# A change to a kernel

A Trainium2 kernel in Tile. Each change is traced through the code before it is run; then its result is given, and at the end why.

## The inputs

From the reference program:

~~~python
D_MODEL = 1024
BATCH = 1
SEQ = 2048
DEPTH = 1
D_INNER = D_MODEL
HEAD_DIM = 64
N_HEADS = D_INNER // HEAD_DIM
N_MIXERS = 2
GRID_W = 64
NA_ROWS = 8
NA_COLS = 16
NA_QBLOCK = 16
NA_KBLOCK = NA_QBLOCK + NA_COLS
DIL_PAIRS = ((128, 1), (512, 4), (2048, 16))
N_DIL_GROUPS = len(DIL_PAIRS)
RMS_EPS = 1e-6
NEG_INF = -1e30
kernel_name = "hybrid_natten_dilated_encoder"
_drawn_inputs = setup_inputs
def setup_inputs(seed: int = 0) -> dict:
    key = jax.random.key(seed)
    ks = jax.random.split(key, 10)
    f32 = jnp.float32
    n_in_a = 4 * D_INNER
    n_in_b = (3 * N_DIL_GROUPS + 1) * D_INNER
    return {
        "x": jax.random.normal(ks[0], (BATCH, SEQ, D_MODEL), f32),
        "norm_0": 1.0 + 0.02 * jax.random.normal(ks[1], (D_MODEL,), f32),
        "w_in_0": jax.random.normal(ks[2], (D_MODEL, n_in_a), f32) * D_MODEL ** -0.5,
        "rpb_0": 0.02 * jax.random.normal(ks[3], (N_HEADS, 2 * NA_ROWS - 1, 2 * NA_COLS - 1), f32),
        "w_out_0": jax.random.normal(ks[4], (D_INNER, D_MODEL), f32) * D_INNER ** -0.5,
        "norm_1": 1.0 + 0.02 * jax.random.normal(ks[5], (D_MODEL,), f32),
        "w_in_1": jax.random.normal(ks[6], (D_MODEL, n_in_b), f32) * D_MODEL ** -0.5,
        "w_out_1": jax.random.normal(ks[7], (D_INNER, D_MODEL), f32) * D_INNER ** -0.5,
        "norm_f": 1.0 + 0.02 * jax.random.normal(ks[8], (D_MODEL,), f32),
    }
def setup_inputs(seed=0):
    import zlib
    import numpy as np
    out = dict(_drawn_inputs(seed))
    spreads = {}
    factors = {'norm_0': 8.0, 'rpb_0': 24.106, 'norm_f': 8.985}
    for name, (base, spread) in spreads.items():
        noise = np.random.default_rng([zlib.crc32(name.encode()), seed]).standard_normal(out[name].shape)
        drawn = base * np.exp(spread * noise) if base else spread * noise
        out[name] = __import__('jax').numpy.asarray(drawn.astype(out[name].dtype))
    for name, factor in factors.items():
        out[name] = (out[name] * factor).astype(out[name].dtype)
    return out
~~~

## The kernel

This version passes the check below.

~~~python
from contextlib import ExitStack
import numpy as np
import concourse.bass as bass
import concourse.tile as tile
from concourse import mybir
from concourse._compat import with_exitstack
from concourse.masks import make_identity
F32 = mybir.dt.float32
F32R = mybir.dt.float32r
BF16 = mybir.dt.bfloat16
AF = mybir.ActivationFunctionType
OP = mybir.AluOpType
PSUM = bass.MemoryType.PSUM
DRAM = bass.MemoryType.DRAM
S, D, H, HD = 2048, 1024, 16, 64
ROWS, GW, KH, KW = 32, 64, 8, 16
NK = D // 128
NU = 4 * D // 256
NP = H // 2
RPB_ROWS, RPB_W = 26, 32
EPS = 1e-6
NEG = -1e30
KEY_ROWS = [(0, 11), (4, 19), (12, 27), (20, 32)]
KEY_COLS = [(0, 24), (8, 40), (24, 56), (40, 64)]
ROW_TYPE = [0, 1, 1, 2]
COL_TYPE = [0, 1, 1, 2]
TYPE_ROWS = [(0, 11), (-4, 11), (-4, 8)]
TYPE_COLS = [(0, 24), (-8, 24), (-8, 16)]
MASK_N = [[(u1 - u0) * (v1 - v0) for v0, v1 in TYPE_COLS] for u0, u1 in TYPE_ROWS]
MASK_ALL = sum(sum(n) for n in MASK_N)
def mask_table():
    out = []
    for t, (u0, u1) in enumerate(TYPE_ROWS):
        T = (0, 1, 3)[t]
        for c, (v0, v1) in enumerate(TYPE_COLS):
            C = (0, 1, 3)[c]
            qr = T * 8 + np.arange(8)[:, None, None, None]
            qc = C * 16 + np.arange(16)[None, :, None, None]
            kr = T * 8 + np.arange(u0, u1)[None, None, :, None]
            kc = C * 16 + np.arange(v0, v1)[None, None, None, :]
            rs = np.clip(qr - KH // 2, 0, ROWS - KH)
            cs = np.clip(qc - KW // 2, 0, GW - KW)
            ok = (kr >= rs) & (kr < rs + KH) & (kc >= cs) & (kc < cs + KW)
            out.append(np.where(ok, 0.0, NEG).astype(np.float32).reshape(128, -1))
    return np.concatenate(out, axis=1)
def blocks(T):
    r0, r1 = KEY_ROWS[T]
    out = []
    for g in range(r0 // 4, (r1 + 3) // 4):
        halves = [h for h in range(2) if abs(2 * T + h - g) <= 1]
        out.append((g, 4 * g - r0, min(4, r1 - 4 * g), halves[0] * 64, len(halves) * 64))
    return out
def rstd(nc, y, total, m, t):
    nc.vector.tensor_scalar(m, total, 1.0 / D, EPS, op0=OP.mult, op1=OP.add)
    nc.scalar.activation(t, m, AF.Sqrt)
    nc.vector.reciprocal(t, t)
    nc.vector.tensor_tensor(y, t, t, OP.mult)
    nc.vector.tensor_tensor(y, y, m, OP.mult)
    nc.vector.tensor_scalar(y, y, -0.5, 1.5, op0=OP.mult, op1=OP.add)
    nc.vector.tensor_tensor(y, y, t, OP.mult)
@with_exitstack
def build(ctx, tc, x, xt, wg, rpb, w_out, n0, nf, masks, out):
    nc = tc.nc
    ctx.enter_context(tc.manual_schedule())
    dram = ctx.enter_context(tc.tile_pool(name="dram", bufs=1, space=DRAM))
    q_hi = [dram.tile([128, S], F32, name=f"q_hi{p}") for p in range(NP)]
    q_lo = [dram.tile([128, S], F32, name=f"q_lo{p}") for p in range(NP)]
    k_hi = [dram.tile([128, S], F32, name=f"k_hi{p}") for p in range(NP)]
    k_lo = [dram.tile([128, S], F32, name=f"k_lo{p}") for p in range(NP)]
    sgd = [dram.tile([128, S], F32, name=f"sgd{p}") for p in range(NP)]
    vd = [dram.tile([2, 4, GW, 8, 128], F32, name=f"vd{u}") for u in range(4)]
    eb = dram.tile([128, H, 480], F32, name="eb")
    one = ctx.enter_context(tc.tile_pool(name="one", bufs=1))
    wide = ctx.enter_context(tc.tile_pool(name="wide", bufs=16))
    slim = ctx.enter_context(tc.tile_pool(name="slim", bufs=36))
    tiny = ctx.enter_context(tc.tile_pool(name="tiny", bufs=4))
    banks = ctx.enter_context(tc.tile_pool(name="banks", bufs=8, space=PSUM))
    def big(shape, dt, name):
        return wide.tile(shape, dt, name=name, tag="wide")
    def row(n, dt, name):
        return slim.tile([128, n], dt, name=name, tag="slim")
    def bank(n, name):
        return banks.tile([128, n], F32, name=name, tag="bank")
    ident = one.tile([128, 128], F32, name="ident")
    make_identity(nc, ident)
    ones = one.tile([128, 128], F32, name="ones")
    nc.vector.memset(ones, 1.0)
    mk = one.tile([128, MASK_ALL], BF16, name="mk")
    rt = one.tile([128, 16], F32, name="rt")
    g0 = one.tile([128, NK], F32, name="g0")
    nc.sync.dma_start(g0, n0)
    def spread_bias(r):
        for c in range(16):
            nc.sync.dma_start(eb[r * 16 + c],
                              bass.AP(tensor=rpb.tensor, offset=rpb.offset + (8 - r) * RPB_W + 7 - c + RPB_W,
                                      ap=[[RPB_ROWS * RPB_W, H], [1, 480]]))
    def load_masks():
        for o in range(0, MASK_ALL, 512):
            n = min(512, MASK_ALL - o)
            t = row(n, F32, "mraw")
            nc.sync.dma_start(t, masks[:, o:o + n])
            nc.scalar.activation(mk[:, o:o + n], t, AF.Copy)
    hh, hl = {}, {}
    rb = [None] * 4
    raws, wh, wl, acc = {}, {}, {}, {}
    lo_engine = [nc.vector]
    def load_x(k, c):
        t = row(512, F32, "xraw")
        nc.sync.dma_start(t, xt[k * 128:(k + 1) * 128, c * 512:(c + 1) * 512])
        raws["x", k, c] = t
    def load_w(u, j):
        t = row(512, F32, "wraw")
        nc.sync.dma_start(t.rearrange("p (k c) -> p k c", c=256), wg[u, :, 2 * j:2 * j + 2, :])
        raws["w", u, j] = t
    def split_w(u, j):
        if j == 0:
            wh[u] = big([128, NK, 256], F32R, "wh")
            wl[u] = big([128, NK, 256], F32R, "wl")
        t = raws.pop(("w", u, j)).rearrange("p (k c) -> p k c", c=256)
        s = slice(2 * j, 2 * j + 2)
        nc.scalar.activation(wh[u][:, s], t, AF.Copy)
        lo_engine[0].tensor_tensor(wl[u][:, s], t, wh[u][:, s].bitcast(F32), OP.subtract)
    def split_x(k, c):
        t = raws["x", k, c]
        if c == 0:
            hh[k, c] = row(512, F32R, "hh")
            hl[k, c] = row(512, F32R, "hl")
        elif k % 4 == 0:
            a, b = big([128, 4, 512], F32R, "hhw"), big([128, 4, 512], F32R, "hlw")
            for i in range(4):
                hh[k + i, c], hl[k + i, c] = a[:, i], b[:, i]
        if c and k % 2:
            nc.vector.tensor_scalar(hh[k, c], t, g0[:, k:k + 1], None, op0=OP.mult)
        else:
            nc.scalar.activation(hh[k, c], t, AF.Copy, scale=g0[:, k:k + 1])
        nc.vector.scalar_tensor_tensor(hl[k, c], t, g0[:, k:k + 1], hh[k, c].bitcast(F32),
                                       op0=OP.mult, op1=OP.subtract)
        if c:
            square(k, c)
    def square(k, c):
        t = raws.pop(("x", k, c))
        if k == 0:
            acc[c] = row(512, F32, "acc")
            nc.scalar.activation(acc[c], t, AF.Square)
        else:
            sq = row(512, F32, "sq")
            nc.scalar.activation(sq, t, AF.Square)
            nc.gpsimd.tensor_tensor(acc[c], acc[c], sq, OP.add)
    def stats(c):
        p = bank(16, "prt")
        for i in range(4):
            nc.tensor.matmul(p[:, i:i + 1], acc[c][:, i * 128:(i + 1) * 128], ones[:, :1], start=True, stop=True)
        m = tiny.tile([128, 4], F32, name="m")
        t = tiny.tile([128, 4], F32, name="t")
        rstd(nc, rt[:, 4 * c:4 * c + 4], p[:, :4], m, t)
        dg = row(512, F32, "dg")
        for i in range(4):
            nc.gpsimd.tensor_scalar(dg[:, i * 128:(i + 1) * 128], ident, rt[:, 4 * c + i:4 * c + i + 1], 1.0,
                                    op0=OP.mult, op1=OP.mult)
        return dg
    def spread_rstd(c, dg):
        p = bank(512, "prb")
        nc.tensor.matmul(p, ones, dg, start=True, stop=True)
        rb[c] = row(512, F32, "rb")
        nc.scalar.activation(rb[c], p, AF.Copy)
    def tiled(t):
        return t.rearrange("p (r C c) -> p C r c", r=8, c=16)
    def blocked(t):
        return t.rearrange("p (C r c) -> p C r c", r=8, c=16)
    def group(u, a, c):
        p = bank(512, "pp")
        cols = slice(a * 128, a * 128 + 128)
        order = (lambda t: t) if u // 4 == 1 else tiled
        for k in range(NK):
            nc.tensor.matmul(p, wh[u][:, k, cols], order(hh[k, c]), start=(k == 0), stop=False)
        for k in range(NK):
            nc.tensor.matmul(p, wh[u][:, k, cols], order(hl[k, c]), start=False, stop=False)
            nc.tensor.matmul(p, wl[u][:, k, cols], order(hh[k, c]), start=False, stop=(k == NK - 1))
        return p
    def first_groups(u):
        ps = [bank(512, "pp") for _ in range(2)]
        for k in range(NK):
            for a, p in enumerate(ps):
                w = slice(a * 128, a * 128 + 128)
                nc.tensor.matmul(p, wh[u][:, k, w], tiled(hh[k, 0]), start=(k == 0), stop=False)
                nc.tensor.matmul(p, wh[u][:, k, w], tiled(hl[k, 0]), start=False, stop=False)
                nc.tensor.matmul(p, wl[u][:, k, w], tiled(hh[k, 0]), start=False, stop=(k == NK - 1))
        return ps
    def evac(u, a, c, p):
        kind, hp = divmod(u, 4)
        hp = 2 * hp + a
        s = slice(c * 512, c * 512 + 512)
        tmp = row(512, F32, "tmp")
        if kind == 1:
            nc.vector.tensor_tensor(tmp, p, rb[c], OP.mult)
        else:
            nc.vector.tensor_tensor(blocked(tmp), blocked(p), tiled(rb[c]), OP.mult)
        if kind == 3:
            sg = row(512, F32, "sg")
            nc.scalar.activation(sg, tmp, AF.Silu)
            nc.sync.dma_start(sgd[hp][:, s], sg)
            return
        hi = row(512, F32R, "hi")
        lo = row(512, F32R, "lo")
        if kind == 0:
            nc.scalar.activation(hi, tmp, AF.Copy, scale=HD ** -0.5)
            nc.vector.scalar_tensor_tensor(lo, tmp, HD ** -0.5, hi.bitcast(F32), op0=OP.mult, op1=OP.subtract)
        else:
            nc.scalar.activation(hi, tmp, AF.Copy)
            nc.gpsimd.tensor_tensor(lo, tmp, hi.bitcast(F32), OP.subtract)
        dh, dl = (q_hi, q_lo) if kind == 0 else (k_hi, k_lo)
        nc.sync.dma_start(dh[hp][:, s], hi.bitcast(F32))
        nc.sync.dma_start(dl[hp][:, s], lo.bitcast(F32))
    def group_v(u, t):
        c, o = divmod(t, 4)
        o = slice(o * 128, o * 128 + 128)
        p = bank(256, "pv")
        for k in range(NK):
            nc.tensor.matmul(p, hh[k, c][:, o], wh[u][:, k], start=(k == 0), stop=False)
            nc.tensor.matmul(p, hh[k, c][:, o], wl[u][:, k], start=False, stop=False)
            nc.tensor.matmul(p, hl[k, c][:, o], wh[u][:, k], start=False, stop=(k == NK - 1))
        v = row(256, F32, "v")
        nc.scalar.activation(v, p, AF.Copy, scale=rt[:, t:t + 1])
        dst = vd[u - 8].rearrange("h r c g d -> g (r c) h d")[t // 2, t % 2 * 128:t % 2 * 128 + 128]
        nc.sync.dma_start(dst, v.rearrange("p (h d) -> p h d", h=2))
    KT, VT, QT, EM, SG, E = {}, {}, {}, {}, {}, {}
    og = {}
    def load_k(p):
        for s in range(2):
            t = big([128, S], F32R, f"kt{s}")
            KT[p, s] = t
            a, b = slice(s * 64, s * 64 + 64), slice(64 - s * 64, 128 - s * 64)
            nc.sync.dma_start(t[a].bitcast(F32), k_hi[p][a])
            nc.sync.dma_start(t[b].bitcast(F32), k_lo[p][a])
    def load_e(p):
        for s in range(2):
            t = row(480, F32, "e")
            E[p, s] = t.rearrange("p (u v) -> p u v", v=32)
            nc.sync.dma_start(t, eb[:, 2 * p + s])
    def load_v(p):
        VT[p] = [big([128, 2, 8, 128], F32, f"vt{i}") for i in range(2)]
        src = vd[p // 2][p % 2].rearrange("r c g d -> r c (g d)")
        for C, (c0, c1) in enumerate(KEY_COLS):
            nc.sync.dma_start(VT[p][C // 2][:4 * (c1 - c0), C % 2].rearrange("p g d -> p (g d)"), src[:, c0:c1])
    def load_q(p, T):
        s = slice(T * 512, T * 512 + 512)
        t = [row(512, F32R, n) for n in ("qa", "qb", "ql")]
        QT[p, T] = t
        for i in range(2):
            src = q_hi[p][i * 64:i * 64 + 64, s]
            nc.sync.dma_start(t[i].bitcast(F32), bass.AP(tensor=src.tensor, offset=src.offset,
                                                         ap=[[0, 2]] + [list(d) for d in src.ap]))
        nc.sync.dma_start(t[2].bitcast(F32), q_lo[p][:, s])
    def load_sg(p, T):
        SG[p, T] = row(512, F32, "sgt")
        nc.sync.dma_start(SG[p, T], sgd[p][:, T * 512:T * 512 + 512])
    todo = [[], []]
    def bias(p, ty):
        def add(s, cty):
            m0 = sum(sum(n) for n in MASK_N[:ty]) + sum(MASK_N[ty][:cty])
            (u0, u1), (v0, v1) = TYPE_ROWS[ty], TYPE_COLS[cty]
            n = MASK_N[ty][cty]
            t = row(n, F32, "em")
            EM[p, ty, cty, s] = t
            sh = lambda a: a.rearrange("p (u v) -> p u v", v=v1 - v0)
            (nc.vector if ty == 1 else nc.gpsimd).tensor_tensor(
                sh(t), E[p, s][:, u0 + 4:u1 + 4, v0 + 8:v1 + 8], sh(mk[:, m0:m0 + n]), OP.add)
        for cty in range(3):
            for s in range(2):
                todo[ty == 1].append((add, s, cty))
    def drain(*n):
        for q, m in zip(todo, n):
            for _ in range(min(m, len(q))):
                f, *a = q.pop(0)
                f(*a)
    steps = [(p, T, C) for p in range(NP) for T in range(4) for C in range(4)]
    N = len(steps)
    X, PT, O, ST = {}, {}, {}, {}
    def scores(i):
        p, T, C = steps[i]
        (r0, r1), (c0, c1) = KEY_ROWS[T], KEY_COLS[C]
        n = (r1 - r0) * (c1 - c0)
        qs = slice(C * 128, C * 128 + 128)
        pst = [bank(n, f"s{s}") for s in range(2)]
        keys = [KT[p, s].rearrange("p (r c) -> p r c", c=GW)[:, r0:r1, c0:c1] for s in range(2)]
        for s in range(2):
            nc.tensor.matmul(pst[s], QT[p, T][s][:, qs], keys[s], start=True, stop=False)
        for s in range(2):
            a = slice(s * 64, s * 64 + 64)
            nc.tensor.matmul(pst[s], QT[p, T][2][a, qs], keys[s][a], start=False, stop=True)
        ST[i] = st = tiny.tile([128, 6], F32, name="st")
        X[i] = [row(n, F32, f"x{s}") for s in range(2)]
        for s in range(2):
            nc.vector.tensor_tensor_reduce(X[i][s], pst[s], EM[p, ROW_TYPE[T], COL_TYPE[C], s], -1.0, 1e38,
                                           OP.add, OP.min, st[:, s:s + 1])
        for s in range(2):
            nc.scalar.activation(X[i][s], X[i][s], AF.Exp, bias=st[:, s:s + 1], scale=-1.0,
                                 accum_out=st[:, 2 + s:3 + s])
    def normalise(i):
        st = ST.pop(i)
        nc.vector.reciprocal(st[:, 4:6], st[:, 2:4])
        for s in range(2):
            nc.gpsimd.tensor_scalar(X[i][s], X[i][s], st[:, 4 + s:5 + s], 1.0, op0=OP.mult, op1=OP.mult)
    def transposes(i):
        p, T, C = steps[i]
        w = KEY_COLS[C][1] - KEY_COLS[C][0]
        PT[i] = {}
        xs = X.pop(i)
        bl = blocks(T)
        full = [b for b in bl if b[2] == 4]
        part = [b for b in bl if b[2] < 4]
        def turn(s, pp, o, blk):
            g, lr, nr, q0, nq = blk
            nc.tensor.transpose(pp[:nr * w, o:o + nq], xs[s][q0:q0 + nq, lr * w:(lr + nr) * w],
                                ident[q0:q0 + nq, q0:q0 + nq])
        t = [row(448 if s == 0 else 320, F32, f"ptb{s}") for s in range(2)]
        if part:
            pc = bank(128, "pc")
            for s in range(2):
                turn(s, pc, 64 * s, part[0])
                PT[i][s, part[0][0]] = (t[0], 320 + 64 * s)
        for s in range(2):
            pp = bank(320, f"pt{s}")
            o = 0
            for blk in full:
                turn(s, pp, o, blk)
                PT[i][s, blk[0]] = (t[s], o)
                o += blk[4]
            if s:
                nc.scalar.activation(t[s][:4 * w, :o], pp[:4 * w, :o], AF.Copy)
            else:
                if part:
                    k = part[0][2] * w
                    nc.scalar.activation(t[0][:k, 320:448], pc[:k], AF.Copy)
                nc.vector.tensor_copy(t[s][:4 * w, :o], pp[:4 * w, :o])
    def values(i):
        p, T, C = steps[i]
        if C == 0:
            O[p, T] = bank(512, "o")
        o = O[p, T]
        bl = sorted(blocks(T), key=lambda b: -b[4])
        w = KEY_COLS[C][1] - KEY_COLS[C][0]
        pts = PT.pop(i)
        for j, (g, lr, nr, q0, nq) in enumerate(bl):
            for s in range(2):
                t, at = pts[s, g]
                nc.tensor.matmul(o[s * 64:s * 64 + 64, C * 128 + q0:C * 128 + q0 + nq],
                                 VT[p][C // 2][:nr * w, C % 2, g, s * 64:s * 64 + 64],
                                 t[:nr * w, at:at + nq],
                                 start=(j == 0), stop=(j == len(bl) - 1), skip_group_check=True)
        if C == 3:
            if T == 0:
                og[p] = big([128, S], F32, "og")
            nc.vector.tensor_tensor(og[p][:, T * 512:T * 512 + 512], o, SG[p, T], OP.mult)
    oh, ol, wo = [], {}, {}
    def load_wo(m):
        if m < 2 * NK:
            k, j = divmod(m, 2)
            wo[m] = row(512, F32, "wo")
            nc.sync.dma_start(wo[m], w_out[k * 128:(k + 1) * 128, j * 512:j * 512 + 512])
    def split_wo(m):
        if m == 0:
            oh.extend(big([128, 2, D], F32R, "oh") for _ in range(4))
            load_wo(0)
            load_wo(1)
        load_wo(m + 2)
        k, j = divmod(m, 2)
        t = wo.pop(m)
        h = oh[k // 2][:, k % 2, j * 512:j * 512 + 512]
        nc.vector.tensor_copy(h, t)
        ol[k, j] = row(512, F32R, "ol")
        nc.gpsimd.tensor_tensor(ol[k, j], t, h.bitcast(F32), OP.subtract)
    def step(i):
        m = i - (N - 12)
        if 0 <= m < 16:
            split_wo(m)
        if i < N:
            p, T, C = steps[i]
            if C == 0:
                load_sg(p, T)
                if T + 1 < 4:
                    load_q(p, T + 1)
                elif p + 1 < NP:
                    load_q(p + 1, 0)
                if T == 1 and p + 1 < NP:
                    load_k(p + 1)
                    load_v(p + 1)
            if (T, C) in ((0, 0), (1, 1)):
                bias(p, ROW_TYPE[T + 1] if T == 0 else 2)
            elif (T, C) == (2, 1) and p + 1 < NP:
                load_e(p + 1)
            elif (T, C) == (3, 0) and p + 1 < NP:
                bias(p + 1, 0)
        if 0 <= i - 3 < N:
            transposes(i - 3)
        if i < N:
            scores(i)
        if 0 <= i - 1 < N:
            normalise(i - 1)
        drain(1, 1)
        if 0 <= i - 4 < N:
            values(i - 4)
    order = [12, 13, 14, 15, 8, 9, 10, 11]
    for i in range(4):
        order += [4 + i, i]
    items = []
    for k in range(NK):
        if k % 2 == 0:
            items.append((load_w, split_w, order[0], k // 2))
        items.append((load_x, split_x, k, 0))
    items += [(load_x, split_x, k, c) for c in range(1, 4) for k in range(NK)]
    items += [(load_w, split_w, u, j) for u in order[1:] for j in range(4)]
    AHEAD = 8
    for it in items[:AHEAD]:
        it[0](*it[2:])
    done = [0]
    def consume(n):
        for _ in range(n):
            if done[0] == len(items):
                return
            it = items[done[0]]
            it[1](*it[2:])
            done[0] += 1
            if done[0] + AHEAD - 1 < len(items):
                nx = items[done[0] + AHEAD - 1]
                nx[0](*nx[2:])
    z = row(512, BF16, "z")
    nc.gpsimd.memset(z, 0.0)
    zp = bank(512, "zp")
    for _ in range(10):
        nc.tensor.matmul(zp, z[:, :128], z, start=True, stop=True)
    consume(12)
    lo_engine[0] = nc.gpsimd
    for n, u in enumerate(order):
        if n == 1:
            load_masks()
        if 2 <= n < 10:
            spread_bias(n - 2)
        last = n + 1 == len(order)
        for c in range(4):
            if n == 0:
                if c == 0:
                    pa, pb = first_groups(u)
                    for k in range(NK):
                        square(k, 0)
                    consume(8)
                else:
                    pa = group(u, 0, c)
                    dg = stats(c - 1)
                    consume(8 if c < 3 else 4)
                    pb = group(u, 1, c)
                    spread_rstd(c - 1, dg)
                    evac(u, 0, c - 1, held[0])
                    evac(u, 1, c - 1, held[1])
                held = (pa, pb)
                continue
            consume(1)
            if n == 1 and c == 0:
                pa = group(u, 0, 0)
                dg = stats(3)
                pb = group(u, 1, 0)
                spread_rstd(3, dg)
                evac(order[0], 0, 3, held[0])
                evac(order[0], 1, 3, held[1])
                evac(u, 0, 0, pa)
                evac(u, 1, 0, pb)
                continue
            if u // 4 == 2:
                for i in range(4):
                    group_v(u, 4 * c + i)
            else:
                for a in range(2):
                    evac(u, a, c, group(u, a, c))
                    if last and c == 3 and a == 0:
                        step(1)
            if last and c == 0:
                load_e(0)
                load_q(0, 0)
                load_k(0)
                bias(0, 0)
            if last and c == 1:
                load_v(0)
                drain(6, 6)
            if last and c == 2:
                step(0)
    for i in range(2, N + 4):
        step(i)
    nfb = [row(512, F32, "nfb") for _ in range(2)]
    XR, G = {}, {}
    for j in range(2):
        nc.sync.dma_start(nfb[j], bass.AP(tensor=nf.tensor, offset=nf.offset + 512 * j, ap=[[0, 128], [1, 512]]))
    def load_res(n):
        XR[n] = [row(512, F32, "xr") for _ in range(2)]
        for j in range(2):
            nc.sync.dma_start(XR[n][j], x[n * 128:n * 128 + 128, 512 * j:512 * j + 512])
    def split_og(n):
        gh = [row(512, F32R, "gh") for _ in range(2)]
        gl = [row(512, F32R, "gl") for _ in range(2)]
        G[n] = [[a[j // 4][:, (j % 4) * 128:(j % 4) * 128 + 128] for j in range(NK)] for a in (gh, gl)]
        for k in range(NK):
            src = og[k][:, n * 128:n * 128 + 128]
            nc.scalar.activation(G[n][0][k], src, AF.Copy)
            nc.vector.tensor_tensor(G[n][1][k], src, G[n][0][k].bitcast(F32), OP.subtract)
    split_og(0)
    load_res(0)
    load_res(1)
    for n in range(16):
        if n + 2 < 16:
            load_res(n + 2)
        gh, gl = G.pop(n)
        pp = [bank(512, f"po{j}") for j in range(2)]
        for j in range(2):
            js = slice(j * 512, j * 512 + 512)
            for k in range(NK):
                nc.tensor.matmul(pp[j], gh[k], oh[k // 2][:, k % 2, js], start=(k == 0), stop=False)
                nc.tensor.matmul(pp[j], gl[k], oh[k // 2][:, k % 2, js], start=False, stop=False)
            for k in range(NK):
                nc.tensor.matmul(pp[j], gh[k], ol[k, j], start=False, stop=(k == NK - 1))
        if n + 1 < 16:
            split_og(n + 1)
        xr = XR.pop(n)
        y = [row(512, F32, "y") for _ in range(2)]
        st = tiny.tile([128, 8], F32, name="st3")
        for j in range(2):
            nc.vector.tensor_tensor(y[j], pp[j], xr[j], OP.add)
            nc.scalar.activation(xr[j], y[j], AF.Square, accum_out=st[:, j:j + 1])
        nc.vector.tensor_tensor(st[:, 2:3], st[:, 0:1], st[:, 1:2], OP.add)
        rstd(nc, st[:, 3:4], st[:, 2:3], st[:, 4:5], st[:, 5:6])
        for j in range(2):
            nc.vector.scalar_tensor_tensor(y[j], y[j], st[:, 3:4], nfb[j], op0=OP.mult, op1=OP.mult)
            nc.sync.dma_start(out[n * 128:n * 128 + 128, 512 * j:512 * j + 512], y[j])
def kernel(**inputs):
    import concourse.bacc as _bacc
    from concourse.bass_utils import run_bass_kernel_spmd as _run
    x = np.asarray(inputs["x"]).reshape(S, D)
    xp = x.reshape(4, 8, 4, 16, D).transpose(0, 2, 1, 3, 4).reshape(S, D)
    pad = np.zeros((H, RPB_ROWS, RPB_W), np.asarray(inputs["rpb_0"]).dtype)
    pad[:, 6:6 + 2 * KH - 1, :2 * KW - 1] = np.asarray(inputs["rpb_0"])
    arrays = {
        "x": np.ascontiguousarray(xp),
        "xt": np.ascontiguousarray(x.T),
        "wg": np.ascontiguousarray(np.asarray(inputs["w_in_0"]).reshape(NK, 128, NU, 256).transpose(2, 1, 0, 3)),
        "rpb": pad,
        "w_out": np.ascontiguousarray(np.asarray(inputs["w_out_0"])),
        "n0": np.ascontiguousarray(np.asarray(inputs["norm_0"]).reshape(NK, 128).T),
        "nf": np.ascontiguousarray(np.asarray(inputs["norm_f"])),
        "masks": mask_table(),
    }
    nc = _bacc.Bacc("TRN2", target_bir_lowering=False, num_devices=1)
    args = [nc.dram_tensor(f"in_{n}_dram", a.shape, mybir.dt.from_np(a.dtype), kind="ExternalInput").ap()
            for n, a in arrays.items()]
    args.append(nc.dram_tensor("out_0_dram", (S, D), F32, kind="ExternalOutput").ap())
    with tile.TileContext(nc) as tc:
        build(tc, *args)
    r = _run(nc, [{f"in_{n}_dram": a for n, a in arrays.items()}], core_ids=[0])
    y = r.results[0]["out_0_dram"].reshape(4, 4, 8, 16, D).transpose(0, 2, 1, 3, 4)
    return np.ascontiguousarray(y).reshape(1, S, D)
~~~

## The check

Each version is built for the chip and then run in the instruction-level simulator with its race detector on. The run must end, and the outputs must be finite and agree with the reference within bounds. A version can fail by a data race, a semaphore race, a deadlock, NaN or inf, wrong values, a read of memory that it has not written, or a refusal by the build. The simulator fills memory that was never written with NaN and refuses most reads of bytes that still belong to an earlier tile. Tile gives a tile its slot at its first write; tiles of one tag take their slots in the order in which the code first writes them, while other ready work may be reordered; a deadlock over slots is found when the kernel is built.

## Change 1, to the kernel above

~~~diff
--- before.py
+++ after.py
@@ -135,8 +135,6 @@
             nc.scalar.activation(hh[k, c], t, AF.Copy, scale=g0[:, k:k + 1])
         nc.vector.scalar_tensor_tensor(hl[k, c], t, g0[:, k:k + 1], hh[k, c].bitcast(F32),
                                        op0=OP.mult, op1=OP.subtract)
-        if c:
-            square(k, c)
     def square(k, c):
         t = raws.pop(("x", k, c))
         if k == 0:
@@ -367,9 +365,12 @@
         k, j = divmod(m, 2)
         t = wo.pop(m)
         h = oh[k // 2][:, k % 2, j * 512:j * 512 + 512]
-        nc.vector.tensor_copy(h, t)
+        if m % 2:
+            nc.scalar.activation(h, t, AF.Copy)
+        else:
+            nc.vector.tensor_copy(h, t)
         ol[k, j] = row(512, F32R, "ol")
-        nc.gpsimd.tensor_tensor(ol[k, j], t, h.bitcast(F32), OP.subtract)
+        (nc.vector if m % 2 else nc.gpsimd).tensor_tensor(ol[k, j], t, h.bitcast(F32), OP.subtract)
     def step(i):
         m = i - (N - 12)
         if 0 <= m < 16:
@@ -413,13 +414,15 @@
     AHEAD = 8
     for it in items[:AHEAD]:
         it[0](*it[2:])
-    done = [0]
+    done, late = [0], []
     def consume(n):
         for _ in range(n):
             if done[0] == len(items):
                 return
             it = items[done[0]]
             it[1](*it[2:])
+            if late:
+                square(*late.pop(0))
             done[0] += 1
             if done[0] + AHEAD - 1 < len(items):
                 nx = items[done[0] + AHEAD - 1]
@@ -431,6 +434,10 @@
         nc.tensor.matmul(zp, z[:, :128], z, start=True, stop=True)
     consume(12)
     lo_engine[0] = nc.gpsimd
+    held = {}
+    def flush(u, c):
+        for a, p in enumerate(held.pop(c)):
+            evac(u, a, c, p)
     for n, u in enumerate(order):
         if n == 1:
             load_masks()
@@ -439,51 +446,59 @@
         last = n + 1 == len(order)
         for c in range(4):
             if n == 0:
+                late += [(k, c) for k in range(NK)]
                 if c == 0:
-                    pa, pb = first_groups(u)
-                    for k in range(NK):
-                        square(k, 0)
+                    held[0] = first_groups(u)
                     consume(8)
                 else:
                     pa = group(u, 0, c)
+                    if c > 1:
+                        spread_rstd(c - 2, dg)
+                        flush(u, c - 2)
+                    consume(8 if c < 3 else 4)
+                    held[c] = (pa, group(u, 1, c))
                     dg = stats(c - 1)
-                    consume(8 if c < 3 else 4)
-                    pb = group(u, 1, c)
-                    spread_rstd(c - 1, dg)
-                    evac(u, 0, c - 1, held[0])
-                    evac(u, 1, c - 1, held[1])
-                held = (pa, pb)
+                while c == 3 and late:
+                    square(*late.pop(0))
                 continue
             consume(1)
-            if n == 1 and c == 0:
-                pa = group(u, 0, 0)
-                dg = stats(3)
-                pb = group(u, 1, 0)
-                spread_rstd(3, dg)
-                evac(order[0], 0, 3, held[0])
-                evac(order[0], 1, 3, held[1])
-                evac(u, 0, 0, pa)
-                evac(u, 1, 0, pb)
+            if n == 1 and c < 2:
+                pa = group(u, 0, c)
+                if c == 0:
+                    spread_rstd(2, dg)
+                    flush(order[0], 2)
+                else:
+                    dg = stats(3)
+                pb = group(u, 1, c)
+                if c == 0:
+                    held[0] = (pa, pb)
+                else:
+                    spread_rstd(3, dg)
+                    flush(order[0], 3)
+                    flush(u, 0)
+                    held[1] = (pa, pb)
+                    flush(u, 1)
                 continue
+            if last and c == 0:
+                load_e(0)
+                load_q(0, 0)
+                load_k(0)
             if u // 4 == 2:
                 for i in range(4):
                     group_v(u, 4 * c + i)
             else:
                 for a in range(2):
                     evac(u, a, c, group(u, a, c))
-                    if last and c == 3 and a == 0:
-                        step(1)
+                    if last and c >= 2:
+                        step(2 * c + a - 3)
             if last and c == 0:
-                load_e(0)
-                load_q(0, 0)
-                load_k(0)
                 bias(0, 0)
+                drain(3, 0)
             if last and c == 1:
                 load_v(0)
-                drain(6, 6)
-            if last and c == 2:
+                drain(3, 0)
                 step(0)
-    for i in range(2, N + 4):
+    for i in range(5, N + 4):
         step(i)
     nfb = [row(512, F32, "nfb") for _ in range(2)]
     XR, G = {}, {}
~~~

### Trace

1. The diff, in order.
   - `split_x` drops `if c: square(k, c)`, so "slim" raws with c>0 stay live longer.
   - `split_wo` sends odd m to ScalarE (copy) and VectorE (subtract). Tiles `oh`, `ol` and `wo` are unchanged.
   - `consume` gains a `late` queue that runs one `square` per item.
   - `held` becomes a dict with `flush`. It holds PSUM "bank" tiles.
   - The n == 0 loop moves `stats`, `spread_rstd` and the evacuations later ("bank", "slim", `rt`, `rb`, `acc`).
   - The n == 1 branch covers c = 0 and 1.
   - In the last group `load_e`, `load_q` and `load_k` move before the c = 0 matmuls. The drains become (3, 0). Steps 0 to 4 run at new places, and the final loop starts at 5.

2. Is every square run before its `acc` is read? The first `consume(12)` handles 4 w and 8 x items with `late` empty.
   - At c=0, `late` holds (0..7,0). `consume(8)` splits x(k,1) and squares (k,0).
   - At c=1 it splits x(k,2) and squares (k,1), then `stats(0)` follows.
   - At c=2 it splits x(k,3) and squares (k,2), then `stats(1)`.
   - At c=3, `consume(4)` splits w of unit 13 and squares (0..3,3). `stats(2)` follows, and `while c == 3 and late` finishes (4..7,3).
   - `stats(3)` comes at n=1, c=1.

   Each `acc` has its eight contributions first, and each `raws.pop` key exists once. The item count is still 12+8+8+8+4 = 40, then 56 more over n = 1..14, which makes 96, the list's length.

3. Do `dg`, `rb` and `held` match? `dg` from stats(0) is used by `spread_rstd(0)` at c=2, stats(1) at c=3, stats(2) at n=1 c=0, and stats(3) at n=1 c=1. `flush(u,0)` follows `rb[0]`, and `flush(u,1)` follows `rb[1]`. `flush(order[0],2)` and `flush(order[0],3)` follow `rb[2]` and `rb[3]`. Keys 0 and 1 are popped before unit 13 stores them again. `rt` is read by `group_v` only from n=4. The names and reads hold.

4. PSUM has 8 banks. At n=0 c=3: held[1] 2, held[2] 2, pa 1, prb 1 = 6. At n=1 c=1, `stats(3)`: held[3] 2, held[0] 2, pa 1, prt 1 = 6. With pb and prb, after prt is read, the total is 7. Each accumulation has a bank to itself and begins with `start`; the Trainium skill's PSUM page says that flag clears the bits of the whole bank in the written quadrants, so sharing is the danger, and none appears. 7 of 8.

5. The "slim" tag has 36 slots, and this is where the longer raws bite. hh/hl for c=0 take 16 until the last unit.
   - After `consume(12)`: 16 + 8 raws c0 + 8 raws c1 = 32.
   - During c=0: acc0 is added and sq is transient, so 34 at most, ending at 33.
   - During c=1: acc1 is added, peak 35, ending at 34. stats(0) reads acc0 before `dg` is written, so 34.
   - c=2: dg is replaced by rb0, giving 16 + 8 + 8 + acc1 + rb0 = 34. `evac` kind 3 adds tmp (35) and sg (36). It fits exactly.
   - c=2 consume: acc2 is added and w raws replace the c2 raws; sq brings 36. The end is 16 + 8 c3 + 8 w + acc1 + acc2 + rb0 = 35. stats(1) trades acc1 for dg.
   - c=3: rb1 replaces dg, 35. `flush(u,1)`: tmp is 36, sg would be 37.

6. Does sg at c=3 wait for ever? The Silu on ScalarE needs a slot, and tmp cannot free before it. The squares of c3 need `acc[3]`, which is first written after sg, so those raws do not free.

   acc2 is different. Its squares ran in c=2, and its last reader is `nc.tensor.matmul(p[:, i:i + 1], acc[c]...)` in stats(2), on TensorE. Before that, TensorE has `group(u, 1, 3)`, which needs hh/hl of c=3 (split at c=2), wh[12] and one bank.

   Banks then: held[1] has at most 2, held[2] 2, pa 1, pb 1, prt 1 = 7, and prb was needed only until rb1. Even with prb counted that is 8. None of this TensorE work waits on Silu, so acc2 is released and sg gets its slot. `split_w(13, 0)` writes only "wide" (14 in use, 2 wanted). The second tmp and sg then reuse those of the first. This is a stall, not a cycle.

7. After that: consume's first item frees a w raw, then acc3 and a load follow, staying at 35 or less. By n=1 the rows are 16 + 8 w + acc3 + dg + rb0 + rb1 = 28, so `load_masks` and the evacuations fit.

8. Early loads in the last unit (u=3). "wide": 12 for hhw/hlw, 2 for wh/wl[3], 2 for kt = 16. wh/wl[7] free after n=14. "slim": 16 + 4 rb + 2 E + 3 QT + 3 for evac = 28. Sources: k_hi[0] from unit 4 (n=8), q_hi[0] from unit 0 (n=9), and eb from `spread_bias` at n=2..9, all eight r values. Those DRAM tiles are written earlier in code, so Tile orders the reads. `load_v(0)` at c=1 follows the release of the four c=1 wide tiles.

9. Steps: 0 after c=1; then `2 * c + a - 3` gives 1, 2, 3, 4; then 5 onward. None is skipped or doubled. Does each score have its mask?
   - `bias(0,0)` queues six in todo[0]; drain(3,0) twice empties them before step 0.
   - Step 0 queues ty1. `drain(1, 1)` at steps 0..3 makes (cty0, both s) and (cty1, both s) before `scores(4)`.
   - cty2 arrives at steps 4 and 5, and is read first at step 7.

   values(0) runs in step 4, after load_v and transposes(0) in step 3. SG[0,0] is loaded in step 0. Banks in a step sit beside at most one pp already evacuated.

10. `split_wo`, odd m: ScalarE writes F32R from F32 as `split_w` does, and VectorE subtracts from SBUF into F32R, both legal. Slots for p=7 at m=5 (2,1): wo 3, ol 5, X 6, PT 2, SG 2, QT 6, E 2, EM 8 = 34, and the new ol makes 35. At m=7: wo 3, ol 7, X 6, PT 2, SG 2, QT 6, EM 8 = 34, then 35. The odd tiles moved to VectorE fit without waiting. `ol` is read only in the output loop.

11. No data or semaphore hazard appears. Values are the same sums, with only engines and timing moved. The riskiest place is the 37th slim row at c=3, closed by the acc2 read in `stats(2)`, which TensorE reaches without the blocked Silu. The forecast is a pass, with a slot deadlock as the remaining risk.

Verdict before the run: it passes the check (chance of passing: 84 in 100).

### Result

The version passed the check.

## Why change 1 passed

A near version deadlocked:

~~~text
DeadlockException: Deadlock detected!
Tile xraw_297 (needed by I-298, InstDMACopy from kernel.py::109) is waiting for a slot of tag 'slim' of pool 'slim' (bufs=36); all of that tag's slots are held by hh_165, hh_171, hh_181, hh_187, hh_197, hh_203, hh_213, hh_219, hl_166, hl_172, hl_182, hl_188, hl_198, hl_204, hl_214, hl_220, xraw_132, xraw_134, xraw_138, xraw_140, xraw_144, xraw_163, xraw_175, xraw_179, xraw_185, xraw_191, xraw_195, xraw_201, xraw_207, xraw_211, xraw_217, xraw_223, xraw_279, xraw_283, xraw_287, xraw_291.
If the tiles on a line above must be live at the same time, raise bufs= for their tag or give some of them another tag.
[cut]
~~~

From that version to this one:

~~~diff
--- before.py
+++ after.py
@@ -415,5 +415,5 @@
     for it in items[:AHEAD]:
         it[0](*it[2:])
-    done = [0]
+    done, late = [0], []
     def consume(n):
         for _ in range(n):
@@ -422,4 +422,6 @@
             it = items[done[0]]
             it[1](*it[2:])
+            if late:
+                square(*late.pop(0))
             done[0] += 1
             if done[0] + AHEAD - 1 < len(items):
@@ -445,4 +447,5 @@
         for c in range(4):
             if n == 0:
+                late += [(k, c) for k in range(NK)]
                 if c == 0:
                     held[0] = first_groups(u)
@@ -456,6 +459,6 @@
                     held[c] = (pa, group(u, 1, c))
                     dg = stats(c - 1)
-                for k in range(NK):
-                    square(k, c)
+                while c == 3 and late:
+                    square(*late.pop(0))
                 continue
             consume(1)
~~~

The easiest place to break is the first group, c = 0. After `consume(12)` the "slim" tag, with 36 slots, holds 16 hh/hl and 16 raws, 32 in all. An x raw is now released only by its `square`, while every item of `consume(8)` loads another.

In the near version `for k in range(NK): square(k, c)` stands after `consume(8)`. Four loads fill the tag. The message shows this: 8 hh, 8 hl and 20 xraw hold all 36 slots, and `xraw_297` waits. The first `square` would release a raw, but it needs an `acc` row, first written after that load, so the order of first writes closes the cycle.

Here `if late: square(*late.pop(0))` stands between `it[1](*it[2:])` and the next load. `late += [(k, c) for k in range(NK)]` fills the queue before the loop, so each item frees one raw before it loads one. The count peaks at 34 and ends at 33 for c = 0.

A tight later place is `flush(u, 1)` at c = 3, with 35 rows and tmp and sg on top, 37 wanted. The matmuls of `stats(2)` on TensorE read acc2 and do not depend on that Silu, so the slot comes. The rule on first writes is stated with the check; the message names the holders.

The trace in hindsight. The forecast was right. Steps 5 and 6 decided it: the c = 0 count of 32, 34 at most, 33 at the end, is right, and it contains the place that the near version broke. Step 6's closing of the 37th row through acc2 holds on recount.

Step 4 is false in "Each accumulation has a bank to itself" and "none appears": `prt` takes four `start=True, stop=True` matmuls in columns of one bank. They are harmless, because each is complete in one matmul and nothing is added later. The bank `o` in `values` is shared too: its four C blocks are finished one after the other in their own columns, and the two s halves lie in different quadrants, so no `start` clears bits that an open sum still needs.

The pass settles the slot doubt, since a deadlock over slots is found when the kernel is built.

To carry over. When a tile's last reader is moved later than a loop that loads more tiles of the same tag, count that tag's live tiles load by load, and check that, where all slots are held, a release is written before the next first write or does not depend on it.
